# A change to a kernel

A Trainium2 kernel in raw Bass. Each change is traced through the code before it is run; then its result is given, and at the end why.

## The inputs

From the reference program:

~~~python
D_MODEL = 1024
BATCH = 1
SEQ = 256
DEPTH = 1
N_MEM = 256
EPS = 1e-6
FOX_HEADS = 8
FOX_HEAD_DIM = 64
FOX_WIDTH = FOX_HEADS * FOX_HEAD_DIM
Q_BLOCK = 128
GDN_HEADS = 4
GDN_HEAD_DIM = 128
GDN_WIDTH = GDN_HEADS * GDN_HEAD_DIM
CONV_WIDTH = 4
CHUNK = 64
MIX_WIDTH = FOX_WIDTH + GDN_WIDTH
IN_PROJ_SIZES = (FOX_WIDTH, FOX_WIDTH, FOX_WIDTH, FOX_HEADS,
                 GDN_WIDTH, GDN_WIDTH, GDN_WIDTH, GDN_WIDTH, GDN_HEADS, GDN_HEADS)
IN_PROJ_WIDTH = sum(IN_PROJ_SIZES)
SPLIT_POINTS = tuple(np.cumsum(IN_PROJ_SIZES)[:-1].tolist())
MEM_HEADS = 4
MEM_HEAD_DIM = D_MODEL // MEM_HEADS
D_FF = 2816
FFN_RESIDUAL_WEIGHT = 0.5
CONV_WIDTH_2 = D_MODEL
CONV_TAPS = 31
DIFF_HEADS = 8
DIFF_HEAD_DIM = 64
DIFF_V_DIM = 2 * DIFF_HEAD_DIM
QK_WIDTH = DIFF_HEADS * 2 * DIFF_HEAD_DIM
ATTN_WIDTH = DIFF_HEADS * DIFF_V_DIM
ROPE_THETA = 500000.0
ROPE_DIM = DIFF_HEAD_DIM // 4
IN_SIZES = (CONV_WIDTH_2, CONV_WIDTH_2, QK_WIDTH, QK_WIDTH, ATTN_WIDTH, D_MODEL, D_MODEL)
def setup_inputs(seed=0):
    out = dict(first_inputs(seed))
    for name, value in second_inputs(seed + 1).items():
        if name != "x":
            out[name + "_2"] = value
    return out
def setup_inputs(seed=0):
    import zlib
    import numpy as np
    out = dict(_drawn_inputs(seed))
    spreads = {}
    factors = {'ffn1_post_norm': 3.338,
     'gdn_out_norm': 3.304,
     'mix_post_norm': 2.901,
     'mem_pre_norm': 3.858,
     'mem_kv_norm': 2.733,
     'mem_post_norm': 3.343,
     'ffn2_pre_norm': 4.346,
     'ffn2_post_norm': 6.842,
     'norm1_g_2': 6.874,
     'conv_dw_b_2': 64.0,
     'conv_ln_g_2': 43.695,
     'conv_ln_b_2': 64.0,
     'b_pw2_2': 64.0,
     'q_norm_g_2': 8.0,
     'k_norm_g_2': 8.0,
     'lambda_q1_2': 64.0,
     'lambda_k1_2': 64.0,
     'lambda_q2_2': 8.0,
     'lambda_k2_2': 8.0,
     'subln_g_2': 39.775,
     'norm2_g_2': 6.784,
     'router_bias_2': 8.0}
    for name, (base, spread) in spreads.items():
        noise = np.random.default_rng([zlib.crc32(name.encode()), seed]).standard_normal(out[name].shape)
        drawn = base * np.exp(spread * noise) if base else spread * noise
        out[name] = __import__('jax').numpy.asarray(drawn.astype(out[name].dtype))
    for name, factor in factors.items():
        out[name] = (out[name] * factor).astype(out[name].dtype)
    return out
~~~

## The kernel

This version passes the check below. Parts that the changes do not touch are left out, as marked.

~~~python
from contextlib import ExitStack
import math
import numpy as np
import concourse.bass as bass
from concourse import mybir
F32 = mybir.dt.float32
F32R = mybir.dt.float32r
I32 = mybir.dt.int32
ALU = mybir.AluOpType
ACT = mybir.ActivationFunctionType
AX = mybir.AxisListType
P = 128
D = 1024
DC = D // P
S = 256
T = S // P
EPS = 1e-6
D_FF = 2816
FB = 256
NF = D_FF // FB
N_EXP = 64
NS = 4
SLOT = DC * 512 + 2 * D
LOADS = 3
PEEL = 2
STAGES = "ABCDEF"
NEG = -1e30
LEVELS = 6
ARENA = 16448
class Steps:
    def __init__(self, eng, own):
        self.eng, self.own, self.count = eng, own, {}
    def __call__(self, ins, sem=None):
        sem = self.own if sem is None else sem
        self.count[sem.name] = self.count.get(sem.name, 0) + 1
        ins.then_inc(sem, 1)
        self.eng.wait_ge(sem, self.count[sem.name])
class Queue:
    def __init__(self, eng, full, free):
        self.eng, self.full, self.free, self.n = eng, full, free, 0
    def fill(self):
        if self.n >= 8:
            self.eng.wait_ge(self.free, self.n - 7)
        self.n += 1
        return (self.n - 1) % 8
    def take(self):
        self.n += 1
        self.eng.wait_ge(self.full, self.n)
        return (self.n - 1) % 8
    def emptied(self):
        if self.n:
            self.eng.wait_ge(self.free, self.n)
# ... lines 53 to 65 left out
def program(nc, A, out, ctx):
    sems = {}
    def sem(name):
        if name not in sems:
            sems[name] = ctx.enter_context(nc.semaphore(name))
        return sems[name]
    def sb(name, shape, dt=F32):
        return ctx.enter_context(nc.sbuf_tensor(name, shape, dt))
    ring = [sb(f"ring{i}", [P, SLOT]) for i in range(NS)]
    wide = [r[:, 0:DC * 512].rearrange("p (c n) -> p c n", c=DC) for r in ring]
    down = [r[:, DC * 512:SLOT].rearrange("p (f n) -> p f n", f=2) for r in ring]
    h = sb("h", [P, T, D])
    xn = sb("xn", [P, T, D])
    xT = sb("xT", [P, DC, S])
    ident = sb("ident", [P, P])
    tri1 = sb("tri1", [P, 2 * P])
    tri, ones = tri1[:, 0:P], tri1[:, P:2 * P]
    tri_chunk = sb("tri_chunk", [P, P])
    ones_chunk = sb("ones_chunk", [P, P])
    causal = sb("causal", [P, P])
    causal_chunk = sb("causal_chunk", [P, P])
    levels = sb("levels", [P, LEVELS, P])
    earlier = sb("earlier", [P, 8, 8])
    eps = sb("eps", [P, 1])
    stat = sb("stat", [P, 32])
    sm = sb("sm", [P, 528])
    gainb = [sb(f"gainb{i}", [P, D]) for i in range(2)]
# ... lines 93 to 99 stand in the diff
        names = "abcd"[:len(shape)]
        if len(shape) > 1:
            v = v.rearrange(f"p ({' '.join(names)}) -> p {' '.join(names)}",
                            **{k: s for k, s in zip(names, shape)})
        return v
    def carve(start, *shape):
        end = start + int(np.prod(shape))
        assert end <= ARENA, (start, shape)
        return view(arena, start, shape), end
    def every(ap, *shape):
        for _ in shape:
            ap = ap.unsqueeze(1)
        return ap.to_broadcast([ap.shape[0], *shape, ap.shape[-1]])
    def along(ap, n):
        ap = ap.unsqueeze(len(ap.shape))
        return ap.to_broadcast([*ap.shape[:-1], n])
    psum_full, psum_free = sem("psum_full"), sem("psum_free")
    loaded = [sem(f"slot_loaded{i}") for i in range(NS)]
    v_step, a_step, g_step = sem("vector_step"), sem("scalar_step"), sem("gpsimd_step")
    x_loaded, params_loaded, consts = sem("x_loaded"), sem("params_loaded"), sem("consts_made")
    operands_set = sem("operands_set")
    scalar_in = sem("scalar_input_set")
    scalar_out = sem("scalar_output_set")
    gain_loaded = [sem(f"gain_loaded{i}") for i in range(2)]
    gain_used = sem("gain_used")
    out_done = sem("out_done")
    release = []
    handed = []
    passed = []
    class Pe:
# ... lines 130 to 132 left out
        def slot(self):
            b = self.block
            self.block += 1
            self.eng.wait_ge(loaded[b % NS], 16 * LOADS * (b // NS + 1))
            return b % NS
        def get(self):
            self.sets += 1
            self.eng.wait_ge(operands_set, self.sets)
        def released(self):
            release.append((psum_full, self.q.n))
    class Vec:
# ... lines 144 to 147 left out
        def feed(self):
            self.eng.sem_inc(operands_set, 1)
        def ask(self):
            self.eng.sem_inc(scalar_in, 1)
# ... lines 152 to 173 left out
    class Act:
# ... lines 175 to 177 left out
        def get(self):
            self.ins += 1
            self.eng.wait_ge(scalar_in, self.ins)
        def put(self):
            self.eng.sem_inc(scalar_out, 1)
        def take(self):
            b, full = passed[self.own]
            self.own += 1
            self.eng.wait_ge(psum_full, full)
            return b
        def taken(self):
            self.eng.wait_ge(psum_free, passed[self.own - 1][1])
        def bank(self):
# ... lines 191 to 216 left out
    def vec_residual(v, banks, weight):
# ... lines 218 to 222 left out
        for t in range(T):
            for n in range(2):
                at = slice(n * 512, (n + 1) * 512)
# ... lines 226 to 230 left out
    def vec_to_features(v, dst, chunks, gain=None, tell=True):
# ... lines 232 to 242 left out
    def pe_to_features(pe, src, chunks):
        for c in range(0, chunks, 2):
# ... lines 245 to 249 left out
            ins.then_inc(psum_full, 1)
# ... lines 251 to 253 left out
    def pe_tokens(pe, lhs, n=512, bias=None):
        w = wide[pe.slot()]
        for t in range(T):
# ... lines 257 to 262 left out
            ins.then_inc(psum_full, 1)
        pe.released()
    def pe_features(pe, rhs):
        w = wide[pe.slot()]
        for f in range(0, 4, 2):
# ... lines 268 to 273 left out
            ins.then_inc(psum_full, 1)
        pe.released()
    def pe_product(pe, lhs):
        for _ in range(2):
# ... lines 278 to 285 left out
    def weight(name):
        w = A[name]
        return w.rearrange("l d n -> (l d) n") if len(w.shape) == 3 else w
    def by_feature(name, lo, n=512, natural=False):
        how = "(c p) n -> p c n" if natural else "(p c) n -> p c n"
        return weight(name).rearrange(how, c=DC)[:, :, lo:lo + n]
    class Sp:
        def __init__(self, eng):
            self.eng, self.block = eng, 0
        def load(self, parts):
            b = self.block
            self.block += 1
            if b >= NS:
                self.eng.wait_ge(*release[b - NS])
            pairs = parts(b % NS)
            assert len(pairs) == LOADS
            for dst, src in pairs:
                self.eng.dma_start(dst, src).then_inc(loaded[b % NS], 16)
        def project(self, name, lo, n=512, natural=False):
            src = by_feature(name, lo, n, natural)
            self.load(lambda s: [(wide[s][:, a:b, 0:n], src[:, a:b, :])
                                 for a, b in ((0, 3), (3, 6), (6, 8))])
    ff_sg, ff_end = carve(0, 2, S)
    ff_tmp, ff_end = carve(ff_end, 2, S)
    gate_rows, ff_end = carve(ff_end, NS, S)
    addr = {t: nc.lookup_mloc(x).addr for t, x in (("arena", arena), ("xn", xn), ("xT", xT))}
    def parts_at(name, where, start, *shape):
        return nc.alloc_sbuf_tensor_at(name, [P, *shape], F32R, offset=addr[where] + 4 * start)
# ... lines 314 to 329 left out
    def ff_sems(tag):
        return [sem(f"{tag}_{x}") for x in ("gu_full", "silu_set", "hidden_set", "down_done")]
    def ff_weight_sems(tag):
        return [[sem(f"{tag}_{x}{p}") for p in range(3)] for x in ("high_set", "low_set")]
    def vec_cut_x(v):
        v.do(v.eng.tensor_copy(x_high[:], xT[:]))
        v.do(v.eng.tensor_tensor(x_low[:], xT[:], x_high[:].bitcast(F32), ALU.subtract))
        v.feed()
    def pe_ff(pe, tag, n):
        gu_full, _, hidden_set, down_done = ff_sems(tag)
        _, low_set = ff_weight_sems(tag)
        pe.get()
        pe.q.emptied()
        def second(a, j, first, last):
            b = a + NS * j
            pe.eng.wait_ge(hidden_set, 2 * b + 2)
            pe.eng.wait_ge(low_set[2], b + 1)
            for f in range(2):
                for t in range(T):
                    for i, (w, x) in enumerate(PAIRS):
                        for m in range(2):
                            ins = pe.eng.matmul(
                                ff_bank(t, m)[:], ff_h[x][:, a % 2, f, t * P:(t + 1) * P],
                                ff_w[2][w][:, f, m * 512:(m + 1) * 512],
                                start=first and f == 0 and i == 0,
                                stop=last and f == 1 and i == 2, skip_group_check=True)
            ins.then_inc(down_done, 1)
        for a, j in rounds(pe.eng, n, PEEL):
            b = a + NS * j
            if a >= PEEL:
                pe.eng.wait_ge(hidden_set, 2 * b - 2)
            for f in range(2):
                pe.eng.wait_ge(low_set[f], b + 1)
                bank = ps[4 + 2 * (a % 2) + f]
                for k in range(2):
                    for c in range(DC):
                        for i, (w, x) in enumerate(PAIRS):
                            ins = pe.eng.matmul(bank[:, k * S:(k + 1) * S],
                                                ff_w[f][w][:, c, k, :], (x_high, x_low)[x][:, c, :],
                                                start=c == 0 and i == 0,
                                                stop=c == DC - 1 and i == 2,
                                                skip_group_check=True)
                ins.then_inc(gu_full, 1)
            if a >= 1:
                second(a - 1, j, a == 1, False)
        second(n - 1, 0, False, True)
        release.extend((low_set[2], i + 1) for i in range(n))
        pe.block += n
    def act_ff(ac, tag, n, base):
        gu_full, silu_set, hidden_set, down_done = ff_sems(tag)
        high_set, _ = ff_weight_sems(tag)
        def cut(a, j, p):
            s = (base + a) % NS
            ac.eng.activation(ff_w[p][0][:], raw_piece(s, p), ACT.Copy).then_inc(high_set[p], 1)
        def arrived(a, j):
            ac.eng.wait_ge(loaded[(base + a) % NS], 16 * LOADS * ((base + a) // NS + 1 + j))
        ac.get()
        arrived(0, 0)
        cut(0, 0, 0)
        cut(0, 0, 1)
        for a, j in rounds(ac.eng, n, PEEL):
            b = a + NS * j
            more = a + 1 < n
            for f in range(2):
                ac.eng.wait_ge(gu_full, 2 * b + f + 1)
                if a >= 1:
                    ac.eng.wait_ge(hidden_set, 2 * b + f - 1)
                ac.eng.activation(ff_sg[:, f, :], ps[4 + 2 * (a % 2) + f][:, 0:S],
                                  ACT.Silu).then_inc(silu_set, 1)
                if more:
                    if f == 0:
                        arrived(a + 1, j)
                    cut(a + 1, j, f)
            if a >= 1:
                ac.eng.wait_ge(down_done, b)
            cut(a, j, 2)
    def vec_ff(v, tag, n, base, gate_loaded=None):
        _, silu_set, hidden_set, down_done = ff_sems(tag)
        high_set, low_set = ff_weight_sems(tag)
        hidden_step = sem(f"{tag}_hidden_step")
        v.ask()
        def cut(a, j, p):
            v.eng.wait_ge(high_set[p], a + NS * j + 1)
            v.eng.tensor_tensor(ff_w[p][1][:], raw_piece((base + a) % NS, p),
                                ff_w[p][0][:].bitcast(F32), ALU.subtract).then_inc(low_set[p], 1)
# ... lines 415 to 446 left out
        base = []
# ... lines 448 to 480 left out
    STAGE_PARTS = {"A": dense("ffn1", 0), "D": dense("ffn2", 4)}
    FH, FD = 8, 64
    GH, GD, CH = 4, 128, 64
# ... lines 484 to 504 left out
        softT, _ = carve(0, 3 * FH, P)
# ... lines 506 to 945 left out
    def memory():
        MH, HC = 4, 2
# ... lines 948 to 1040 left out
            def take(dst, n):
                for c in range(0, DC, 2):
                    b = v.q.take()
                    do(e.tensor_copy(dst[:, c:c + 2, :], view(ps[b], 0, (2, S))), psum_free)
# ... lines 1045 to 1104 left out
    BIAS0 = ARENA - D
    bias_rows, _ = carve(BIAS0, D)
    bias_loaded = sem("bias_rows_loaded")
# ... lines 1108 to 1111 left out
    def pe_mod(pe, which, parts, halves=(0, 1)):
# ... lines 1113 to 1129 left out
    def vec_mod_parts(v, parts, halves=(0, 1)):
# ... lines 1131 to 1163 left out
    def hybrid():
        TAPS, MAPS, HD, HEADS = 31, 16, 64, 8
# ... lines 1166 to 1214 left out
        def pool_part(eng, g, gains_before):
# ... lines 1216 to 1218 left out
            eng.dma_start(bias_rows[0:6], A["b_ada_2"].rearrange("l (j n) -> (l j) n", j=6))\
               .then_inc(bias_loaded, 16)
            eng.dma_start(bias_rows[6:7], A["b_pw2_2"]).then_inc(bias_loaded, 16)
# ... lines 1222 to 1224 left out
        def pe_part(pe):
            mm, tr = pe.eng.matmul, pe.eng.transpose
            pe.get()
            pe.eng.wait_ge(bias_loaded, 32)
# ... lines 1229 to 1237 left out
            ins.then_inc(psum_full, 1)
# ... lines 1239 to 1246 left out
            for t in range(T):
                for c in range(0, DC, 4):
# ... lines 1249 to 1252 left out
                    ins.then_inc(psum_full, 1)
# ... lines 1254 to 1263 left out
            for t in range(T):
                kw = (t + 1) * P
                for maps in bank_heads(t, MAPS):
# ... lines 1267 to 1272 left out
                    ins.then_inc(psum_full, 1)
            for t in range(T):
                pe.get()
                blocks = [(hd, k) for hd in range(HEADS) for k in range(t + 1)]
                for i in range(0, len(blocks), 4):
# ... lines 1278 to 1281 left out
                    ins.then_inc(psum_full, 1)
                pe.get()
                for h0 in range(0, HEADS, 4):
# ... lines 1285 to 1290 left out
                    ins.then_inc(psum_full, 1)
# ... lines 1292 to 1296 left out
        def vec_part(v):
            e, do = v.eng, v.do
            tt, ts, cp, stt = e.tensor_tensor, e.tensor_scalar, e.tensor_copy, \
# ... lines 1300 to 1314 left out
            left = 2 * math.pi
            for bits in (2.0 ** -5, 2.0 ** -15, None):
                part = float(np.float32(left)) if bits is None else round(left / bits) * bits
# ... lines 1318 to 1347 left out
            for n, (i, c) in enumerate(steps):
                src = u[:, c, i:i + S]
# ... lines 1350 to 1360 left out
            for i in range(2):
                at = slice(i * T, (i + 1) * T)
# ... lines 1363 to 1461 left out
        def act_part(a):
# ... lines 1463 to 1474 left out
            for i in range(3):
                for n in range(2):
                    for t in range(T):
                        b = a.take()
                        dst = qk[:, i * T + t, n * 8:(n + 1) * 8, :] if i < 2 else \
                            val[:, t, n * 512:(n + 1) * 512]
                        src = view(ps[b], 0, (8, HD)) if i < 2 else ps[b][:]
                        f(dst, src, ACT.Copy).then_inc(psum_free, 1)
# ... lines 1483 to 1495 left out
            for c in range(0, DC, 2):
                bank = a.bank()
# ... lines 1498 to 1514 left out
        def gate_to_dram(a, i):
            for n in range(2):
                for t in range(T):
                    b = a.take()
                    a.eng.activation(gate_stages[i][:, t, n * 512:(n + 1) * 512], ps[b][:],
                                     ACT.Sigmoid).then_inc(psum_free, 1)
# ... lines 1521 to 1523 left out
        def sp_part(sp):
            sp_mod(sp, SCALE1)
            sp_mod(sp, SHIFT1)
            for lo in range(0, 7 * D, 512):
                sp.project("w_in_2", lo)
            for lo in (0, 512):
                sp.project("w_pw2_2", lo, natural=True)
            sp_mod(sp, GATE1)
            for lo in (0, 512):
                sp.project("w_out_2", lo)
        return (pe_part, vec_part, act_part, sp_part), pool_part
    if "E" in STAGES:
# ... lines 1536 to 1542 stand in the diff
        gates, e = carve(e, T, N_EXP)
        scores, e = carve(e, T, N_EXP)
        choice, e = carve(e, T, N_EXP)
# ... lines 1546 to 1562 stand in the diff
            if load_bias:
                g(eng.memset(bias_rows, 0.0))
                eng.dma_start(bias_rows[0:6], A["b_ada_2"].rearrange("l (j n) -> (l j) n", j=6))\
                   .then_inc(bias_loaded, 16)
                eng.dma_start(bias_rows[6:7], A["b_pw2_2"]).then_inc(bias_loaded, 16)
            eng.dma_start(router, weight("w_router_2").rearrange("(p c) n -> p c n", c=DC))\
# ... lines 1569 to 1612 stand in the diff
                v.answer()
            v.feed()
            vec_norm(v, h)
            g = v.gain()
            vec_mod_parts(v, parts_F)
            for n in range(2):
                at = slice(n * 512, (n + 1) * 512)
                b = v.q.take()
                do(e.scalar_tensor_tensor(scale2[:, at], ps[b][:], 1.0, g[:, at],
                                          ALU.add, ALU.mult), psum_free)
            vec_mod(v, shift2, parts_F)
# ... lines 1624 to 1639 stand in the diff
                    do(e.max(best[:, t, g_, :], choice[:, t, g_ * PER:(g_ + 1) * PER]))
            do(tt(gsum, best[:, :, :, 0], best[:, :, :, 1], ALU.add))
            for t in range(T):
                mine, other = along(gsum[:, t], GROUPS), every(gsum[:, t], GROUPS)
                do(tt(more[:, t], other, mine, ALU.is_equal))
                do(tt(more[:, t], more[:, t], earlier[:], ALU.mult))
                do(tt(left[:, t].rearrange("p (a b) -> p a b", a=GROUPS), other, mine, ALU.is_gt))
                do(tt(more[:, t], more[:, t],
                      left[:, t].rearrange("p (a b) -> p a b", a=GROUPS), ALU.add))
            do(e.tensor_reduce(rank, more, AX.X, ALU.add))
            do(ts(rank, rank, TOP_GROUPS - 0.5, NEG, ALU.is_gt, ALU.mult))
            for t in range(T):
                by_group = choice[:, t].rearrange("p (g e) -> p g e", g=GROUPS)
# ... lines 1653 to 1719 stand in the diff
    def _(eng):
        pe = Pe(eng)
        eng.wait_ge(consts, 1)
        for i, (pe_part, _, _, _) in enumerate(stages):
            if i == min(1, len(stages) - 1):
                eng.wait_ge(consts, 2)
                eng.wait_ge(params_loaded, 16 * (len(params) - PRE_GAINS))
            pe_part(pe)
    @block.vector
    def _(eng):
        v = Vec(eng)
# ... lines 1731 to 1733 left out
        for i, (_, vec_part, _, _) in enumerate(stages):
# ... lines 1735 to 1740 left out
    def _(eng):
        a = Act(eng)
        for i, (dst, src) in enumerate(params):
# ... lines 1744 to 1746 left out
        for i, (_, _, act_part, _) in enumerate(stages):
# ... lines 1748 to 1755 left out
    def _(eng):
        g = Steps(eng, g_step)
        def select(ap, pattern, base, mult, op, fill):
            g(eng.affine_select(out=ap, in_=ap, pattern=pattern, compare_op=op, fill=fill,
                                base=base, channel_multiplier=mult))
        half = slice(0, P // 2)
# ... lines 1762 to 1777 left out
        g(eng.memset(causal[:], 0.0))
        select(causal[:], [[-1, P]], 0, 1, ALU.is_ge, NEG)
        g(eng.memset(causal_chunk[:], 0.0))
        select(causal_chunk[:], [[1, P]], 0, -1, ALU.is_ge, NEG)
        g(eng.memset(causal_chunk[half, rest], NEG))
        g(eng.memset(earlier[:], 1.0))
        select(earlier[:], [[1, 8], [-1, 8]], 0, 0, ALU.is_gt, 0.0)
        g(eng.memset(levels[:], 0.0))
        for k in range(LEVELS):
            w = 1 << k
            part = levels[:, k, :].rearrange("p (i c) -> p i c", c=2 * w)[:, :, w:2 * w]
# ... lines 1789 to 1794 stand in the diff
                eng.wait_ge(gain_used, k - 1)
            eng.dma_start(gainb[k % 2][:], A[name][0].partition_broadcast(P))\
               .then_inc(gain_loaded[k % 2], 16)
        if "E" in STAGES:
            pool_E(eng, g, gain_order.index("norm1_g_2"))
        if "F" in STAGES:
            pool_F(eng, g, "E" not in STAGES)
    @block.sync
    def _(eng):
        sp = Sp(eng)
        eng.dma_start(h[:], A["x"].rearrange("b (t p) d -> p (b t) d", p=P)).then_inc(x_loaded, 16)
        for _, _, _, sp_part in stages:
# ... lines 1807 to 1820 left out
~~~

## The check

Each version is built for the chip and then run in the instruction-level simulator with its race detector on. The run must end, and the outputs must be finite and agree with the reference within bounds. A version can fail by a data race, a semaphore race, a deadlock, NaN or inf, wrong values, a read of memory that it has not written, or a refusal by the build. The simulator fills memory that was never written with NaN and refuses most reads of bytes that still belong to an earlier tile.

## Change 1, to the kernel above

~~~diff
--- before.py
+++ after.py
@@ -93,7 +93,6 @@
     preg = sb("preg", [P, 5, DC])
     arena = sb("arena", [P, ARENA])
     ps = [ctx.enter_context(nc.psum_tensor(f"bank{i}", [P, 512], F32)) for i in range(8)]
-    gates_dram = nc.dram_tensor("gates_by_expert", [N_EXP, S], F32).ap()
     hybrid_gates = nc.dram_tensor("hybrid_gates", [2, P, T, D], F32).ap()
     def view(t, start, shape):
         v = t[:, start:start + int(np.prod(shape))]
@@ -1536,7 +1535,50 @@
         STAGE_PARTS["E"], pool_E = hybrid()
     def experts():
         GROUPS, PER, TOP_GROUPS, SCALE = 8, 8, 4, 2.5
-        router, e = carve(ff_end, DC, N_EXP)
+        SEATS, OVER, PAIRED = 64, 32, 2
+        COLS = N_EXP + OVER
+        NPAIR = COLS // 2
+        NQUAD = COLS // 4
+        AHEAD = 2
+        LATE = [(13 * x) % OVER for x in range(OVER)]
+        quads, one, two = [], 0, 0
+        for q in range(NQUAD):
+            late = 0 if q < AHEAD else \
+                (q - AHEAD + 1) * OVER // (NQUAD - AHEAD) - (q - AHEAD) * OVER // (NQUAD - AHEAD)
+            first = slice(0, 4, 2) if late == 2 else slice(0, 4 - late)
+            after = slice(1, 4, 2) if late == 2 else slice(4 - late, 4)
+            quads.append((one, 4 - late, first, N_EXP + two, late, after))
+            one, two = one + 4 - late, two + late
+        assert (one, two) == (N_EXP, OVER)
+        column = [0] * COLS
+        for q, (c0, n0, at0, c1, n1, at1) in enumerate(quads):
+            for c, n, at in ((c0, n0, at0), (c1, n1, at1)):
+                for k, m in enumerate(range(4)[at][:n]):
+                    column[4 * q + m] = c + k
+        def rounded(name, start, *shape):
+            n = int(np.prod(shape))
+            assert start + n <= ARENA
+            return parts_at(name, "arena", start, *shape), start + n
+        e = 0
+        tok_high, e = rounded("tokens_high", e, T, DC, P)
+        tok_low, e = rounded("tokens_low", e, T, DC, P)
+        picks, seated, y_high = [None] * 2, [None] * 2, None
+        for i in range(2):
+            picks[i], e = rounded(f"picks{i}", e, T, 4, SEATS)
+            seated[i], e = rounded(f"seated{i}", e, S)
+        y_high, e = rounded("y_high", e, 2, 512)
+        y_low, e = rounded("y_low", e, 2, 512)
+        sg, e = carve(e, 256)
+        hid, e = carve(e, 256)
+        hidT, e = carve(e, 2, P)
+        turn, e = carve(e, T, COLS)
+        seat, e = carve(e, T, COLS, 2)
+        count1, e = carve(e, P)
+        token1, e = carve(e, S)
+        own, e = carve(e, 2, 2)
+        sh_sg, e = carve(e, 2, S)
+        sh_hid, e = carve(e, 2, S)
+        router, e = carve(e, DC, N_EXP)
         gate2 = gainb[(len(gain_order)) % 2][:]
         scale2, e = carve(e, D)
         shift2, e = carve(e, D)
@@ -1546,17 +1588,41 @@
         left, e = carve(e, T, N_EXP)
         best, e = carve(e, T, GROUPS, 8)
         more, e = carve(e, T, GROUPS, GROUPS)
-        gatesT, e = carve(e, S)
         bias64, e = carve(e, N_EXP)
         parts_F, e = carve(e, 2, 512)
         assert e <= BIAS0
+        turnT = view(arena, BIAS0, (S,))
+        gatesT = view(arena, BIAS0 + S, (S,))
+        late_of = view(arena, BIAS0 + 2 * S, (OVER,))
+        before = view(arena, BIAS0 + 2 * S + OVER, (OVER,))
+        late_turn = view(arena, BIAS0 + 2 * S + 2 * OVER, (OVER,))
         gsum, rank, total = view(sm, 0, (T, GROUPS)), view(sm, 16, (T, GROUPS)), \
             view(sm, 32, (T,))
-        router_loaded, gates_stored = sem("router_loaded"), sem("gates_stored")
-        gate_loaded = [sem(f"gate_row_loaded{i}") for i in range(NS)]
-        hidden_set = ff_sems("moe")[2]
-        NB = N_EXP + 1
+        many, blocks, upto, since = (view(sm, 40 + 2 * i, (2,)) for i in range(4))
+        late_rows = view(sm, 48, (OVER,))
+        late_no = sb("late_block_numbers", [P, OVER])
+        live = sb("block_has_tokens", [1, COLS], I32)
+        late_expert = sb("late_block_expert", [1, OVER], I32)
+        packed = [x[:].rearrange("p a b -> p (a b)").rearrange("p (c n) -> p c n", c=DC)
+                  for x in (xn, xT)]
+        router_loaded = sem("router_loaded")
+        tokens_high_set, tokens_low_set = sem("tokens_high_set"), sem("tokens_low_set")
+        shared_full, shared_silu = sem("shared_gu_full"), sem("shared_silu_set")
+        shared_hid, shared_done = sem("shared_hidden_set"), sem("shared_down_done")
+        mask_set, rank_full = sem("expert_mask_set"), sem("expert_rank_full")
+        tables_set, tables_full = sem("late_tables_set"), sem("late_tables_full")
+        late_full, late_set, live_set = sem("late_full"), sem("late_set"), sem("live_set")
+        picks_set, pick_full, packed_set = sem("picks_set"), sem("pick_full"), sem("packed_set")
+        own_full, own_set, seated_set = sem("own_full"), sem("own_set"), sem("seated_set")
+        gu_full, silu_set, hid_set = sem("pair_gu_full"), sem("pair_silu_set"), sem("pair_hid_set")
+        hidT_full, hidT_set = sem("pair_hidT_full"), sem("pair_hidT_set")
+        y_full, y_high_set, y_low_set = sem("pair_y_full"), sem("y_high_set"), sem("y_low_set")
+        routed_done = sem("routed_done")
+        gu_in = [sem(f"expert_gu_in{i}") for i in range(NS)]
+        down_in = [sem(f"expert_down_in{i}") for i in range(NS)]
         base = []
+        def slot_of(k):
+            return (base[0] + 1 + k) % NS
         def pool_part(eng, g, load_bias):
             if not load_bias:
                 eng.wait_ge(arena_free, 1)
@@ -1569,44 +1635,159 @@
                .then_inc(router_loaded, 16)
             eng.dma_start(bias64, A["router_bias_2"][0].partition_broadcast(P))\
                .then_inc(router_loaded, 16)
-            eng.wait_ge(gates_stored, 16)
-            def gate_row(x, slot):
-                eng.dma_start(gate_rows[:, slot, :].unsqueeze(1),
-                              gates_dram[bass.ds(x, 1), :].partition_broadcast(P))\
-                   .then_inc(gate_loaded[slot], 16)
-            for x in range(NS):
-                gate_row(x, x)
-            with eng.Fori(0, N_EXP // NS - 1) as j:
-                for i in range(NS):
-                    eng.wait_ge(hidden_set, 2 * (NS * j + i + 1) + 2)
-                    gate_row(NS * j + NS + i, i)
         def pe_part(pe):
-            mm, tr = pe.eng.matmul, pe.eng.transpose
-            pe.get()
-            pe.eng.wait_ge(bias_loaded, 32)
+            mm, tr, wait = pe.eng.matmul, pe.eng.transpose, pe.eng.wait_ge
+            pe.get()
+            wait(bias_loaded, 32)
             pe_mod(pe, SCALE2, parts_F)
             pe_mod(pe, SHIFT2, parts_F)
             pe_mod(pe, GATE2, parts_F, (0,))
             pe.get()
             pe_to_features(pe, strided(xn), DC)
             pe.get()
-            pe.eng.wait_ge(router_loaded, 32)
+            wait(router_loaded, 32)
             b = pe.q.fill()
             for t in range(T):
                 for c in range(DC):
                     ins = mm(ps[b][:, t * N_EXP:(t + 1) * N_EXP], xT[:, c, t * P:(t + 1) * P],
                              router[:, c, :], start=c == 0, stop=c == DC - 1)
+            mm(ps[b][:, 128:256], ones, tri, start=True, stop=True)
+            ins = mm(ps[b][:, 256:258], tri, ones[:, 0:2], start=True, stop=True)
             ins.then_inc(psum_full, 1)
             pe_mod(pe, GATE2, parts_F, (1,))
-            pe.get()
-            b = pe.q.fill()
-            for t in range(T):
-                ins = tr(ps[b][0:N_EXP, t * P:(t + 1) * P], gates[:, t, :], ident[:])
-            ins.then_inc(psum_full, 1)
+            pe.q.emptied()
             base.append(pe.block)
-            pe_ff(pe, "moe", NB)
+            s = pe.slot()
+            for f in range(2):
+                for k in range(2):
+                    for c in range(DC):
+                        at = slice((2 * k + f) * P, (2 * k + f + 1) * P)
+                        ins = mm(ps[4 + f][:, k * S:(k + 1) * S], wide[s][:, c, at], xT[:, c, :],
+                                 start=c == 0, stop=c == DC - 1)
+                ins.then_inc(shared_full, 1)
+            def shared_down(t):
+                for f in range(2):
+                    for n in range(2):
+                        ins = mm(ps[2 * t + n][:], sh_hid[:, f, t * P:(t + 1) * P],
+                                 down[s][:, f, n * 512:(n + 1) * 512], start=f == 0, stop=False,
+                                 skip_group_check=True)
+                return ins
+            def pick(q, k):
+                bank = ps[6 + k % 2]
+                for n in range(2):
+                    c = 2 * k + n
+                    for t in range(T):
+                        for x, part in enumerate((tok_high, tok_low)):
+                            ins = mm(bank[:, n * 256:(n + 1) * 256], part[:, t, c, :],
+                                     picks[q % 2][:, t].rearrange("p m s -> p (m s)"),
+                                     start=t == 0 and x == 0, stop=t == T - 1 and x == 1)
+                ins.then_inc(pick_full, 1)
+            def owners(i):
+                for t in range(T):
+                    for g in range(2):
+                        r = slice(SEATS * g, SEATS * (g + 1))
+                        m = 2 * (i % 2) + g
+                        ins = mm(ps[4 + i % 2][r, 256:258],
+                                 picks[i // 2 % 2][:, t, m, :].bitcast(F32),
+                                 seat[:, t, column[2 * i + g], :], start=t == 0, stop=t == T - 1)
+                ins.then_inc(own_full, 1)
+            def scatter(i):
+                wait(y_low_set, 2 * (i + 1))
+                wait(seated_set, i + 1)
+                for t in range(T):
+                    for n in range(2):
+                        for part in (y_high, y_low):
+                            ins = mm(ps[2 * t + n][:], seated[i % 2][:, t * P:(t + 1) * P],
+                                     part[:, n, :], start=False,
+                                     stop=i == NPAIR - 1 and part is y_low, skip_group_check=True)
+                return ins
+            wait(mask_set, 1)
+            mm(ps[7][:, 0:64], tri, left[:, 0], start=True, stop=True)
+            mm(ps[7][:, 64:128], tri, left[:, 1], start=True, stop=False)
+            mm(ps[7][:, 64:128], ones, left[:, 0], start=False, stop=True)
+            for t in range(T):
+                mm(ps[7][:, 128:192], ones, left[:, t], start=t == 0, stop=t == T - 1)
+            for t in range(T):
+                ins = mm(ps[7][0:N_EXP, 192:194], left[:, t], ones[:, 0:2], start=t == 0,
+                         stop=t == T - 1)
+            ins.then_inc(rank_full, 1)
+            wait(shared_hid, 2)
+            shared_down(0)
+            wait(tables_set, 1)
+            mm(ps[7][0:N_EXP, 200:202], tri[0:N_EXP, 0:N_EXP], blocks[0:N_EXP], start=True,
+               stop=True)
+            for t in range(T):
+                tr(ps[6][0:N_EXP, t * P:(t + 1) * P], turn[:, t, 0:N_EXP], ident[:])
+                ins = tr(ps[6][0:N_EXP, S + t * P:S + (t + 1) * P], gates[:, t, :], ident[:])
+            ins.then_inc(tables_full, 1)
+            shared_down(1).then_inc(shared_done, 1)
+            release.append((shared_done, 1))
+            pe.block += COLS
+            wait(tables_set, 2)
+            few = slice(0, N_EXP)
+            for t in range(T):
+                at = slice(256 + t * OVER, 256 + (t + 1) * OVER)
+                mm(ps[7][:, at], turnT[few, t * P:(t + 1) * P], late_of[few], start=True, stop=False)
+                mm(ps[7][:, at], ones[few], late_turn[few], start=False, stop=True)
+                at = slice(320 + t * OVER, 320 + (t + 1) * OVER)
+                mm(ps[7][:, at], gatesT[few, t * P:(t + 1) * P], late_of[few], start=True, stop=True)
+            mm(ps[7][0:32, 384:384 + OVER], seat[few, 0, 0, 0:1].to_broadcast([N_EXP, 32]), late_of[few],
+               start=True, stop=True).then_inc(late_full, 1)
+            wait(tokens_high_set, 1)
+            wait(tokens_low_set, 1)
+            wait(picks_set, 1)
+            owners(0)
+            for k in range(4):
+                if k % 2:
+                    wait(late_set, 1)
+                if k >= 2:
+                    wait(packed_set, k - 1)
+                pick(0, k)
+            for i in range(NPAIR):
+                q, half = i // 2, i % 2
+                slots = [slot_of(2 * i + g) for g in range(2)]
+                use = [(2 * i + g) // NS + 1 for g in range(2)]
+                for g in range(2):
+                    wait(gu_in[slots[g]], 32 * use[g])
+                wait(packed_set, 4 * (q + 1))
+                wait(own_set, i + 1)
+                for c in range(DC):
+                    for g in range(2):
+                        at = half * P + g * SEATS
+                        ins = mm(ps[4 + half][SEATS * g:SEATS * (g + 1), :],
+                                 packed[q % 2][:, c, at:at + SEATS], wide[slots[g]][:, c, :],
+                                 start=c == 0, stop=c == DC - 1, skip_group_check=True)
+                ins.then_inc(gu_full, 1)
+                if i:
+                    scatter(i - 1)
+                if i + 1 < NPAIR:
+                    owners(i + 1)
+                if q + 1 < NQUAD:
+                    wait(picks_set, q + 2)
+                    pick(q + 1, 2 * half)
+                wait(hid_set, i + 1)
+                for j in range(2):
+                    ins = tr(ps[4 + half][:, j * P:(j + 1) * P], hid[:, j * P:(j + 1) * P],
+                             ident[:])
+                ins.then_inc(hidT_full, 1)
+                if q + 1 < NQUAD:
+                    pick(q + 1, 2 * half + 1)
+                for g in range(2):
+                    wait(down_in[slots[g]], 16 * use[g])
+                wait(hidT_set, i + 1)
+                for n in range(2):
+                    if q + 1 < NQUAD:
+                        wait(packed_set, 4 * (q + 1) + 2 * half + n + 1)
+                    for j in range(2):
+                        for g in range(2):
+                            r = slice(SEATS * g, SEATS * (g + 1))
+                            ins = mm(ps[6 + n][r, :], hidT[:, j, r],
+                                     down[slots[g]][:, j, n * 512:(n + 1) * 512],
+                                     start=j == 0, stop=j == 1, skip_group_check=True)
+                    ins.then_inc(y_full, 1)
+            scatter(NPAIR - 1).then_inc(routed_done, 1)
         def vec_part(v):
-            e, do = v.eng, v.do
+            e, do, wait = v.eng, v.do, v.eng.wait_ge
             tt, ts, cp = e.tensor_tensor, e.tensor_scalar, e.tensor_copy
             if "E" not in STAGES:
                 v.ask()
@@ -1624,16 +1805,25 @@
             for t in range(T):
                 do(tt(xn[:, t], xn[:, t], scale2, ALU.mult))
                 do(tt(xn[:, t], xn[:, t], shift2, ALU.add))
+            v.ask()
             vec_mod_parts(v, parts_F, (0,))
             b = v.q.take()
             do(cp(gate2[:, 0:512], ps[b][:]), psum_free)
             v.feed()
             vec_to_features(v, xT, DC)
+            wait(tokens_high_set, 1)
+            do(tt(tok_low[:], xn[:].rearrange("p t (q c) -> p t c q", c=DC),
+                  tok_high[:].bitcast(F32), ALU.subtract), tokens_low_set)
             b = v.q.take()
-            do(cp(left, view(ps[b], 0, (T, N_EXP))), psum_free)
+            do(cp(left, view(ps[b], 0, (T, N_EXP))))
+            do(cp(count1, ps[b][:, 128:256]))
+            do(cp(seat[:, 0, :, 0], ps[b][:, 256:257].to_broadcast([P, COLS])), psum_free)
             v.ask()
+            do(cp(token1[:, 0:P], count1))
+            do(ts(token1[:, P:S], count1, float(P), None, ALU.add))
+            do(ts(seat[:, 1, :, 0], seat[:, 0, :, 0], float(P), None, ALU.add))
             v.answer()
-            e.wait_ge(router_loaded, 32)
+            wait(router_loaded, 32)
             do(tt(choice, scores, every(bias64, T), ALU.add))
             for t in range(T):
                 for g_ in range(GROUPS):
@@ -1653,67 +1843,163 @@
                 do(tt(by_group, by_group, along(rank[:, t], PER), ALU.add))
                 do(e.max(best[:, t, 0, :], choice[:, t]))
                 do(e.match_replace(left[:, t], best[:, t, 0, :], choice[:, t], 2 * NEG))
-            do(tt(left, left, choice, ALU.not_equal))
+            do(tt(left, left, choice, ALU.not_equal), mask_set)
             do(tt(gates, scores, left, ALU.mult))
             do(e.tensor_reduce(total, gates, AX.X, ALU.add))
             do(e.reciprocal(total, total))
             do(ts(total, total, SCALE, None, ALU.mult))
             do(tt(gates, gates, along(total, N_EXP), ALU.mult))
+            do(cp(seat[:, :, 0:N_EXP, 1], gates))
             vec_mod_parts(v, parts_F, (1,))
             b = v.q.take()
             do(cp(gate2[:, 512:D], ps[b][:]), psum_free)
-            v.feed()
-            b = v.q.take()
-            do(cp(gatesT[0:N_EXP], ps[b][0:N_EXP, 0:S]), psum_free)
-            v.ask()
-            vec_cut_x(v)
-            e.wait_ge(gates_stored, 16)
-            vec_ff(v, "moe", NB, base[0], gate_loaded)
+            for f in range(2):
+                wait(shared_silu, f + 1)
+                do(tt(sh_hid[:, f], sh_sg[:, f], ps[4 + f][:, S:2 * S], ALU.mult), shared_hid)
+            def choose(q):
+                c0, n0, at0, c1, n1, at1 = quads[q]
+                for t in range(T):
+                    for c, n, at in ((c0, n0, at0), (c1, n1, at1)):
+                        if n:
+                            last = t == T - 1 and (c == c1 or not n1)
+                            do(tt(picks[q % 2][:, t, at, :], every(count1[:, 0:SEATS], n),
+                                  along(turn[:, t, c:c + n], SEATS), ALU.is_equal),
+                               picks_set if last else None)
+            def seats(i):
+                wait(own_full, i + 1)
+                do(cp(own[:, i % 2], ps[4 + i % 2][:, 256:258]), own_set)
+                do(ts(seated[i % 2][:], token1, own[:, i % 2, 0:1], None, ALU.is_equal),
+                   seated_set)
+            wait(rank_full, 1)
+            do(tt(turn[:, :, 0:N_EXP], view(ps[7], 0, (T, N_EXP)), left, ALU.mult))
+            do(ts(live[:, 0:N_EXP], ps[7][0:1, 128:192], 0.5, None, ALU.is_gt), live_set)
+            few = slice(0, N_EXP)
+            do(cp(many[few], ps[7][few, 192:194]))
+            do(ts(blocks[few], many[few], SEATS + 0.5, None, ALU.is_gt))
+            for k in (2, 3):
+                do(e.scalar_tensor_tensor(blocks[few], many[few], k * SEATS + 0.5, blocks[few],
+                                          ALU.is_gt, ALU.add), tables_set if k == 3 else None)
+            choose(0)
+            wait(tables_full, 1)
+            do(cp(upto[few], ps[7][few, 200:202]))
+            do(tt(since[few], upto[few], blocks[few], ALU.subtract))
+            do(ts(late_of[few], late_no[few], upto[few, 0:1], None, ALU.is_lt))
+            do(ts(before[few], late_no[few], since[few, 0:1], None, ALU.is_lt))
+            do(tt(late_of[few], late_of[few], before[few], ALU.subtract))
+            do(ts(late_turn[few], late_no[few], since[few, 0:1], 1.0, ALU.subtract, ALU.add))
+            do(ts(late_turn[few], late_turn[few], -float(SEATS), None, ALU.mult))
+            do(tt(late_turn[few], late_turn[few], late_of[few], ALU.mult))
+            do(cp(turnT[few], ps[6][few, 0:S]))
+            do(cp(gatesT[few], ps[6][few, S:2 * S]), tables_set)
+            choose(1)
+            wait(late_full, 1)
+            do(cp(turn[:, :, N_EXP:COLS], view(ps[7], 256, (T, OVER))))
+            do(cp(seat[:, :, N_EXP:COLS, 1], view(ps[7], 320, (T, OVER))))
+            do(cp(late_rows[0:1], ps[7][0:1, 384:384 + OVER]))
+            do(ts(live[:, N_EXP:COLS], late_rows[0:1], 0.5, None, ALU.is_gt))
+            do(ts(late_expert[:], late_rows[0:1], -1.0, 0.0, ALU.add, ALU.max), late_set)
+            seats(0)
+            for i in range(NPAIR):
+                half = i % 2
+                wait(silu_set, i + 1)
+                do(e.scalar_tensor_tensor(hid, ps[4 + half][:, 256:512], own[:, half, 1:2], sg,
+                                          ALU.mult, ALU.mult), hid_set)
+                wait(hidT_full, i + 1)
+                do(cp(hidT, view(ps[4 + half], 0, (2, P))), hidT_set)
+                if i + 1 < NPAIR:
+                    seats(i + 1)
+                if half and i // 2 + 2 < NQUAD:
+                    choose(i // 2 + 2)
+                for n in range(2):
+                    wait(y_high_set, 2 * i + n + 1)
+                    do(tt(y_low[:, n, :], ps[6 + n][:], y_high[:, n, :].bitcast(F32),
+                          ALU.subtract), y_low_set)
+            wait(routed_done, 1)
             vec_gated_product(v, ff_bank, gate2)
         def act_part(a):
+            f, do, wait = a.eng.activation, a.do, a.eng.wait_ge
             if "E" not in STAGES:
                 a.get()
                 a.do(a.eng.activation(cT[:], cT[:], ACT.Silu))
                 a.put()
             act_norm(a, h)
             a.get()
-            a.do(a.eng.activation(scores, left, ACT.Sigmoid))
+            do(f(tok_high[:], xn[:].rearrange("p t (q c) -> p t c q", c=DC), ACT.Copy),
+               tokens_high_set)
+            a.get()
+            do(f(scores, left, ACT.Sigmoid))
             a.put()
-            a.get()
-            a.eng.dma_start(gates_dram, gatesT[0:N_EXP]).then_inc(gates_stored, 16)
-            a.eng.wait_ge(gates_stored, 16)
-            act_ff(a, "moe", NB, base[0])
+            for k in range(2):
+                wait(shared_full, k + 1)
+                do(f(sh_sg[:, k], ps[4 + k][:, 0:S], ACT.Silu), shared_silu)
+            def pack(n):
+                q, k = n // 4, n % 4
+                wait(pick_full, n + 1)
+                do(f(packed[q % 2][:, 2 * k:2 * k + 2, :], view(ps[6 + k % 2], 0, (2, 256)),
+                     ACT.Copy), packed_set)
+            for k in range(4):
+                pack(k)
+            for i in range(NPAIR):
+                half = i % 2
+                wait(gu_full, i + 1)
+                do(f(sg, ps[4 + half][:, 0:256], ACT.Silu), silu_set)
+                if i // 2 + 1 < NQUAD:
+                    for k in range(2):
+                        pack(4 * (i // 2 + 1) + 2 * half + k)
+                for n in range(2):
+                    wait(y_full, 2 * i + n + 1)
+                    do(f(y_high[:, n, :], ps[6 + n][:], ACT.Copy), y_high_set)
         def sp_part(sp):
             sp_mod(sp, SCALE2)
             sp_mod(sp, SHIFT2)
             sp_mod(sp, GATE2)
+            wait = sp.eng.wait_ge
             gu = A["w_exp_gu_2"].rearrange("l e (p c) n -> (l e) p c n", c=DC)
             dn = A["w_exp_down_2"].rearrange("l e (f p) n -> (l e) p f n", p=P)
-            def parts(x):
-                return lambda s: [
-                    (wide[s][:, 0:4, :].unsqueeze(1),
-                     gu[bass.ds(x, 1), :, 0:4, :].rearrange("e p c n -> p e c n")),
-                    (wide[s][:, 4:8, :].unsqueeze(1),
-                     gu[bass.ds(x, 1), :, 4:8, :].rearrange("e p c n -> p e c n")),
-                    (down[s].unsqueeze(1), dn[bass.ds(x, 1)].rearrange("e p f n -> p e f n"))]
-            sg = weight("w_sh_gu_2").rearrange("(p c) n -> p c n", c=DC)
+            sg_ = weight("w_sh_gu_2").rearrange("(p c) n -> p c n", c=DC)
             sd = weight("w_sh_down_2").rearrange("(f p) n -> p f n", p=P)
-            sp.load(lambda s: [(wide[s][:, 0:4, :], sg[:, 0:4, :]),
-                               (wide[s][:, 4:8, :], sg[:, 4:8, :]), (down[s], sd)])
-            for b in range(1, NS):
-                sp.load(parts(b - 1))
-            low_set = ff_weight_sems("moe")[1]
-            with sp.eng.Fori(0, N_EXP // NS - 1) as j:
-                for i in range(NS):
-                    sp.eng.wait_ge(low_set[2], NS * j + i + 1)
-                    s = (base[0] + i) % NS
-                    for dst, src in parts(NS * j + NS + i - 1)(s):
-                        sp.eng.dma_start(dst, src).then_inc(loaded[s], 16)
-            sp.block += N_EXP - NS
-            sp.load(parts(N_EXP - 1))
-        return (pe_part, vec_part, act_part, sp_part), pool_part
+            sp.load(lambda s: [(wide[s][:, 0:4, :], sg_[:, 0:4, :]),
+                               (wide[s][:, 4:8, :], sg_[:, 4:8, :]), (down[s], sd)])
+            def expert(c):
+                if c < N_EXP:
+                    return c
+                x = c - N_EXP
+                return sp.eng.value_load(late_expert[0:1, x:x + 1], min_val=0, max_val=N_EXP - 1)
+            for i in range(NPAIR):
+                here = [(k, column[k], slot_of(k)) for k in (2 * i, 2 * i + 1)]
+                if i == AHEAD:
+                    wait(live_set, 1)
+                if i == 2 * AHEAD:
+                    wait(late_set, 1)
+                if i < AHEAD:
+                    for k, c, s in here:
+                        wait(*release[base[0] + 1 + k - NS])
+                        for a in (0, 4):
+                            sp.eng.dma_start(wide[s][:, a:a + 4, :], gu[c][:, a:a + 4, :])\
+                              .then_inc(gu_in[s], 16)
+                        sp.eng.dma_start(down[s], dn[c]).then_inc(down_in[s], 16)
+                    continue
+                which = [(expert(c), sp.eng.value_load(live[0:1, c:c + 1], min_val=0, max_val=1))
+                         for _, c, _ in here]
+                wait(gu_full, i - 1)
+                for (k, c, s), (x, some) in zip(here, which):
+                    for a in (0, 4):
+                        sp.eng.dma_start(wide[s][:, a:a + 4, :].unsqueeze(1),
+                                         gu[bass.ds(x, 1), :, a:a + 4, :].rearrange(
+                                             "e p c n -> p e c n"), cond=some)\
+                          .then_inc(gu_in[s], 16)
+                wait(y_full, 2 * (i - 1))
+                for (k, c, s), (x, some) in zip(here, which):
+                    sp.eng.dma_start(down[s].unsqueeze(1),
+                                     dn[bass.ds(x, 1)].rearrange("e p f n -> p e f n"),
+                                     cond=some).then_inc(down_in[s], 16)
+            sp.block += COLS
+        def late_numbers(eng, g):
+            for x, number in enumerate(LATE):
+                g(eng.memset(late_no[:, x:x + 1], float(number)))
+        return (pe_part, vec_part, act_part, sp_part), pool_part, late_numbers
     if "F" in STAGES:
-        STAGE_PARTS["F"], pool_F = experts()
+        STAGE_PARTS["F"], pool_F, late_numbers = experts()
     stages = [STAGE_PARTS[x] for x in STAGES]
     block = ctx.enter_context(nc.Block())
     @block.tensor
@@ -1789,6 +2075,8 @@
             g(eng.memset(part, 1.0))
             select(part, [[-2 * w, P // (2 * w)], [0, w]], 0, 1, ALU.is_ge, 0.0)
             select(part, [[2 * w, P // (2 * w)], [0, w]], w, -1, ALU.is_gt, 0.0)
+        if "F" in STAGES:
+            late_numbers(eng, g)
         eng.sem_inc(consts, 1)
         for k, name in enumerate(gain_order):
             if k >= 2:
~~~

### Trace

1. Hunks in order.
- `gates_dram` goes.
- `experts()` gets a new arena layout: F32R tokens, picks, seated, y; F32 turn, seat, own and others. It also gets views over `bias_rows`, three small SBUF tensors (`late_no`, `live`, `late_expert`) and about 36 semaphores.
- The pool part loses the gate-row DMAs.
- The PE part replaces `pe_ff` with the shared expert, rank tables, picks, gate/up, transpose, down and scatter over 48 pairs.
- The vector and scalar parts match it.
- The SP part loads 96 blocks, from pair 2 on with `cond=some`.
- The pool engine fills `late_no` before a `consts` increment.

2. Arena sum in words: tokens 4096, picks and seated 1536 (5632), y 2048 (7680), sg/hid/hidT 768 (8448), turn 192, seat 384, count1 128, token1 256, own 4 (9412), sh 1024 (10436), router 512 (10948), scale2 and shift2 2048 (12996), gates/scores/choice 384, left 128, best 128, more 128, bias64 64, parts_F 1024: 14852. `BIAS0` is 15424, so the assert holds. The overlay uses 608 of 1024 words. `turnT` is first written after `tables_full`, which PE raises after its last `pe_mod`, the reader of `bias_rows`.

3. SBUF in bytes: ring 98304; h, xn, xT 24576; constants from `ident` to `levels` 6656; earlier, eps, stat 388; sm 2112; gainb 8192; preg 160; arena 65792: 206180. The new tensors add 128 + 384 + 128 = 640, giving 206820 against about 212992. Other `sb` calls may stand in left-out lines, so the total is not closed, though the growth is small.

4. Removed handshakes. The PE loses the `get` for gates and the one in `pe_ff`; the vector engine loses one `feed` and the one in `vec_cut_x`. Remaining gets: mods, `xn`, `xT`; remaining feeds: after `answer`, inside `vec_mod_parts`, after gate2, inside `vec_to_features`. The scalar engine's two remaining gets match an `ask` after shift2 and an `ask` after seat. The new router bank has one `take` and one `psum_free`, on its last copy. All counts agree.

5. Does the rank arithmetic hold? With inclusive `tri`, `ones.T @ tri` gives 1..128 and `tri.T @ left` the 1-based rank. The second token tile adds `ones.T @ left[:, 0]`. The definition of `tri` is left out, but `since = upto - blocks` also assumes the inclusive form. Unchosen tokens have turn 0 and match no seat in 1..64. For late block x, turn is reduced by 64*(number - since + 1), so ranks 65..128 become 1..64. Extra blocks number ceil(n/64) - 1 < n/64 per expert; 2048 choices give fewer than 32, so `OVER` suffices.

6. PSUM written-bits. `owners` opens groups on rows 0:64 and 64:128 of one bank together. The Trainium skill on PSUM states that a first matmul clears the whole bank only on the 32-partition quadrants written, so interleaved g=0 and g=1 groups keep their bits. The same holds for gate/up and down. `pick` finishes columns 0:256 before starting 256:512. Banks 0-3 start in `shared_down`, and every scatter uses `start=False`.

7. Bank 7 reuse: the rank result is read through `turn`, `live` and `many` before `tables_set` reaches 1; PE waits for that before columns 200:202. Those are copied before `tables_set` 2, which PE awaits before 256:416. `pick(0, 1)` waits for `late_set`. Bank 6's transposes are copied before `tables_set` 2.

8. First pair, i=0: gate/up waits `packed_set` 4 and `own_set` 1. `owners(1)` writes bank 5, last read by the shared expert and closed by `shared_hid` 2. `pick(1, 0)` refills bank 6, whose previous reader is covered by `packed_set` 4. Transposes into bank 4 wait `hid_set` 1. Down into banks 6 and 7 waits `packed_set` 5 and 6.

9. Middle pair, i=20, q=10: `scatter(19)` waits `y_low_set` 40 before `pick(11, 0)` touches bank 6. `picks_set` 12 comes from `choose(11)`, made by the vector engine at i=19, after `hidT_full` 20, so picks of quad 9 are no longer read. `seated[1]` for 21 is written after `hidT_full` 21, which follows `scatter(19)` on the PE; the skill says matmuls complete in program order. `sg`, `hid` and `hidT` are guarded likewise.

10. Last pairs, q=23: no picks follow. Down of 47 overwrites y of 46 after `scatter(46)` waited for `y_low_set` 94. `scatter(47)` raises `routed_done`, awaited before the product. No cycle appears.

11. Weight slots. Block k uses slot base+1+k; k=3 reuses the shared slot behind `release[base[0]]` = `(shared_done, 1)`. For pair i, `gu_full` i-1 proves pair i-2 finished, which is the previous owner of both slots; `y_full` 2(i-1) does it for down. PE waits 32*use and 16*use, full totals, with the next use not yet issued. SP reads `live` after `live_set` 1, and late columns begin in quad 2 (pairs 4 and 5); it waits `late_set` at pair 4.

12. Does a skipped DMA leave NaN or block? Slots were filled unconditionally by blocks 0..3, so stale weights are finite and empty seats multiply them by zero; `token1` starts at 1, so owner 0 matches nothing. Whether a false `cond` still raises the semaphore is a point the Trainium skill does not state. The code's fixed `32 * use` assumes it does. Register use of many `value_load` calls is not stated either.

13. `packed` overwrites xn and xT. PE picks only after both token semaphores, and its earlier reads of xn and xT precede `pick_full`, which the scalar engine awaits. `late_no` is set beside `earlier`, before the same `consts` increment; the vector engine's wait for it is left out.

14. No printed line shows a fault. The riskiest new access is the conditional reload of a live slot, closed by `wait(gu_full, i - 1)` and `wait(y_full, 2 * (i - 1))`. The remaining doubt is the semaphore behaviour of `cond` and register space. The forecast is a pass.

Verdict before the run: it passes the check (chance of passing: 77 in 100).

### Result

The version passed the check. It also gave the right result on a Trainium2 chip.

## Why change 1 passed

A near version failed with a data race:

~~~text
PsumBankConflict: PSUM bank conflict (core 0): DVE READ(bank4) and the earlier PE WRITE(bank4) both use PSUM bank 4, partitions 0-31, and nothing orders them: the earlier instruction is PE instruction #4417 and engine DVE is only synchronized with PE instructions through #4414.
Prior Instruction I-4110 :  PE Matmult out=[dt.float32@bank4_set+256:[[512, 64], [1, 2]]] in=[dt.float32@arena_set+8836:[[16448, 128], [1, 2]], dt.float32@picks0_61_set+384:[[512, 128], [1, 64]]] start_tensor_calc=False stop_tensor_calc=True tile_size=(128, 64) tile_position=(0, 0) 
[cut]
~~~

From that version to this one:

~~~diff
--- before.py
+++ after.py
@@ -1688,5 +1688,5 @@
                         r = slice(SEATS * g, SEATS * (g + 1))
                         m = 2 * (i % 2) + g
-                        ins = mm(ps[5 - i % 2][r, 256:258],
+                        ins = mm(ps[4 + i % 2][r, 256:258],
                                  picks[i // 2 % 2][:, t, m, :].bitcast(F32),
                                  seat[:, t, column[2 * i + g], :], start=t == 0, stop=t == T - 1)
@@ -1732,5 +1732,5 @@
                 at = slice(320 + t * OVER, 320 + (t + 1) * OVER)
                 mm(ps[7][:, at], gatesT[few, t * P:(t + 1) * P], late_of[few], start=True, stop=True)
-            mm(ps[7][0:32, 384:384 + OVER], token1[few, 0:1].to_broadcast([N_EXP, 32]), late_of[few],
+            mm(ps[7][0:32, 384:384 + OVER], seat[few, 0, 0, 0:1].to_broadcast([N_EXP, 32]), late_of[few],
                start=True, stop=True).then_inc(late_full, 1)
             wait(tokens_high_set, 1)
@@ -1751,5 +1751,5 @@
                     wait(gu_in[slots[g]], 32 * use[g])
                 wait(packed_set, 4 * (q + 1))
-                wait(own_set, i)
+                wait(own_set, i + 1)
                 for c in range(DC):
                     for g in range(2):
@@ -1761,4 +1761,6 @@
                 if i:
                     scatter(i - 1)
+                if i + 1 < NPAIR:
+                    owners(i + 1)
                 if q + 1 < NQUAD:
                     wait(picks_set, q + 2)
@@ -1769,6 +1771,4 @@
                              ident[:])
                 ins.then_inc(hidT_full, 1)
-                if i + 1 < NPAIR:
-                    owners(i + 1)
                 if q + 1 < NQUAD:
                     pick(q + 1, 2 * half + 1)
@@ -1868,5 +1868,5 @@
             def seats(i):
                 wait(own_full, i + 1)
-                do(cp(own[:, i % 2], ps[5 - i % 2][:, 256:258]), own_set)
+                do(cp(own[:, i % 2], ps[4 + i % 2][:, 256:258]), own_set)
                 do(ts(seated[i % 2][:], token1, own[:, i % 2, 0:1], None, ALU.is_equal),
                    seated_set)
~~~

The tight place is banks 4 and 5. In this version `owners(i + 1)` runs on the PE before `wait(hid_set, i + 1)`, while the scalar and vector engines may still read pair i's gate/up result in `ps[4 + half]`; in the near version it ran while the vector engine could still read pair i's transposes there. The line that keeps them apart is `ins = mm(ps[4 + i % 2][r, 256:258],`: called with i + 1, it writes the other bank.

That bank's last readers belong to pair i-1. The PE passed them at `wait(hid_set, i + 1)` and `wait(hidT_set, i + 1)` one trip earlier. The next gate/up overwrites the owner columns only after `wait(own_set, i + 1)`.

The near version used `ps[5 - i % 2]` and called `owners(i + 1)` right after `ins.then_inc(hidT_full, 1)`. The diff's other change, from `token1` to `seat` in the late-block matmul, is separate: it makes each late block's sum carry its expert's number plus one instead of a constant 1, and it does not touch banks 4 and 5. Its message fits `owners(1)`, g=0, t=1: `picks0` offset 384 is t=1, m=2, and arena word 8836 is `seat` base 8640 + 192 + 4, column 2. That call hit bank 4 during trip 0. That matmul is the third of the call's four, so #4414, three earlier, is the last transpose, which raises `hidT_full`; the vector read of bank 4 behind that wait is `do(cp(hidT, view(ps[4 + half], 0, (2, P))), hidT_set)`, ordered only behind the transposes.

Different columns do not help: the Trainium skill's PSUM page and the message both forbid unordered access to one bank in the same partitions. On a chip the page predicts `PSUM_COLLISION` for overlapping accesses; no chip run of the near version is shown.

The trace in hindsight. The forecast was right. Steps 8 to 11 carried it, but the risk that the near version shows was closed only for the first trip: step 8 has "`owners(1)` writes bank 5", closed by `shared_hid` 2. For a middle trip such as i=20, `owners(21)` into bank 5 rests on `hidT_set` 20, which no step names. Step 14 ranked the conditional reload as riskiest instead.

Recounted and correct: 14852 words against 15424, 206820 bytes, 36 semaphores, `y_low_set` 40 and 94, `picks_set` 12.

Steps 3, 5 and 13 leaned on left-out lines. Step 12 left the semaphore of a skipped DMA open. The run completing settles that doubt as far as its inputs skip blocks, and the build settles space and registers.

To carry over. When a PE loop issues the next trip's small matmul early, name its PSUM bank for both parities and list every engine still reading that bank at that point. Disjoint columns do not separate them; a different bank or a wait on the last reader does.
